# A change to a kernel

A Trainium2 kernel in raw Bass. Each change is traced through the code before it is run; then its result is given, and at the end why.

## The inputs

From the reference program:

~~~python
D_MODEL = 2048
BATCH = 1
SEQ = 512
DEPTH = 2
DEC_BATCH = 8
DEC_SEQ = 4
PAST_LEN = 2048
PAGE_SIZE = 128
WINDOW = 128
ATT_HEAD_DIM = 64
ATT_Q_HEADS = D_MODEL // ATT_HEAD_DIM
ATT_KV_HEADS = 8
ATT_GROUP = ATT_Q_HEADS // ATT_KV_HEADS
ATT_INNER = ATT_Q_HEADS * ATT_HEAD_DIM
ATT_KV_WIDTH = ATT_KV_HEADS * ATT_HEAD_DIM
ATT_BLOCK = WINDOW
ATT_IN_COLS = ATT_INNER + 2 * ATT_KV_WIDTH + ATT_INNER
M_HEADS = 8
M_DV = D_MODEL // M_HEADS
M_DK = M_DV // 2
M_QK_WIDTH = M_HEADS * M_DK
M_INNER = M_HEADS * M_DV
M_CHUNK = 64
M_IN_COLS = 2 * M_QK_WIDTH + 3 * M_INNER + 2 * M_HEADS
N_ATT_LAYERS = (DEPTH + 1) // 2
N_MLSTM_LAYERS = DEPTH // 2
NORM_EPS = 1e-6
kernel_name = "hybrid_swa_sink_mlstm_sandwich_adaln_step"
_drawn_inputs = setup_inputs
def setup_inputs(seed: int = 0) -> dict:
    key = jax.random.key(seed)
    ks = jax.random.split(key, 24)
    f32 = jnp.float32
    w_buf = min(WINDOW, PAST_LEN)
    nrm = lambda k, shape, s=1.0: (jax.random.normal(k, shape, f32) * s).astype(f32)
    b_if_i = nrm(ks[18], (N_MLSTM_LAYERS, M_HEADS), 0.1)
    b_if_f = jnp.broadcast_to(jnp.linspace(3.0, 6.0, M_HEADS, dtype=f32), (N_MLSTM_LAYERS, M_HEADS)) \
        + nrm(ks[19], (N_MLSTM_LAYERS, M_HEADS), 0.1)
    return {
        "x_prompt": nrm(ks[0], (BATCH, SEQ, D_MODEL)),
        "x_sample": nrm(ks[1], (DEC_BATCH, DEC_SEQ, D_MODEL)),
        "c_prompt": nrm(ks[2], (BATCH, D_MODEL)),
        "c_sample": nrm(ks[3], (DEC_BATCH, D_MODEL)),
        "cache_k": nrm(ks[4], (N_ATT_LAYERS, DEC_BATCH, w_buf, ATT_KV_HEADS, ATT_HEAD_DIM)),
        "cache_v": nrm(ks[5], (N_ATT_LAYERS, DEC_BATCH, w_buf, ATT_KV_HEADS, ATT_HEAD_DIM)),
        "state_C": nrm(ks[6], (N_MLSTM_LAYERS, DEC_BATCH, M_HEADS, M_DK, M_DV)),
        "state_n": nrm(ks[7], (N_MLSTM_LAYERS, DEC_BATCH, M_HEADS, M_DK)),
        "state_m": nrm(ks[8], (N_MLSTM_LAYERS, DEC_BATCH, M_HEADS)),
        "w_ada": nrm(ks[9], (DEPTH, D_MODEL, 3 * D_MODEL), 0.5 * D_MODEL ** -0.5),
        "b_ada": nrm(ks[10], (DEPTH, 3 * D_MODEL), 0.02),
        "g_pre": 1.0 + nrm(ks[11], (DEPTH, D_MODEL), 0.02),
        "g_post": 1.0 + nrm(ks[12], (DEPTH, D_MODEL), 0.02),
        "w_in_attn": nrm(ks[13], (N_ATT_LAYERS, D_MODEL, ATT_IN_COLS), D_MODEL ** -0.5),
        "sinks": nrm(ks[14], (N_ATT_LAYERS, ATT_Q_HEADS), 0.5),
        "w_out_attn": nrm(ks[15], (N_ATT_LAYERS, ATT_INNER, D_MODEL), ATT_INNER ** -0.5),
        "w_in_mlstm": nrm(ks[16], (N_MLSTM_LAYERS, D_MODEL, M_IN_COLS), D_MODEL ** -0.5),
        "b_if_mlstm": jnp.concatenate([b_if_i, b_if_f], axis=-1),
        "g_head_mlstm": 1.0 + nrm(ks[20], (N_MLSTM_LAYERS, M_HEADS, M_DV), 0.02),
        "w_out_mlstm": nrm(ks[17], (N_MLSTM_LAYERS, M_INNER, D_MODEL), M_INNER ** -0.5),
    }
def setup_inputs(seed=0):
    import zlib
    import numpy as np
    out = dict(_drawn_inputs(seed))
    spreads = {}
    factors = {'g_post': 5.008, 'g_head_mlstm': 8.0}
    for name, (base, spread) in spreads.items():
        noise = np.random.default_rng([zlib.crc32(name.encode()), seed]).standard_normal(out[name].shape)
        drawn = base * np.exp(spread * noise) if base else spread * noise
        out[name] = __import__('jax').numpy.asarray(drawn.astype(out[name].dtype))
    for name, factor in factors.items():
        out[name] = (out[name] * factor).astype(out[name].dtype)
    return out
~~~

## The kernel

This version passes the check below. Parts that the changes do not touch are left out, as marked.

~~~python
from contextlib import ExitStack
import numpy as np
import concourse.bass as bass
from concourse import mybir
F32 = mybir.dt.float32
F32R = mybir.dt.float32r
ALU = mybir.AluOpType
ACT = mybir.ActivationFunctionType
AX = mybir.AxisListType.X
ds = bass.ds
P = 128
D = 2048
# ... lines 13 to 15 left out
TS = NB * ND
T = TP + TS
# ... lines 18 to 21 left out
GR = 4
# ... lines 23 to 34 left out
PHASES = [("ada0", 1, "A" * 8), ("l0p", 1, L0P), ("l0", GR - 1, L0K), ("l0z", 1, L0Z), ("out0", 1, "Y" * KT), ("gate", 1, "G"),
# ... lines 36 to 64 left out
def constants():
# ... lines 66 to 71 left out
    for m in range(GR):
        for half in range(2):
            c[:, C_SLS + 2 * m + half] = slopes[8 * m + 4 * (p // 64) + 2 * (p // 32 % 2) + half]
# ... lines 75 to 117 left out
A0 = offsets([("q", 4 * TP), ("qs", P), ("kT", P + T), ("kS", P + T), ("vT", T), ("vtok", TP),
              ("vks", 256), ("kout", P), ("ckraw", 1024), ("cv", 1024), ("ckT", 1024), ("ckS", 1024),
              ("soft", 1540), ("negd", 768), ("negs", 1056)])
# ... lines 121 to 125 left out
def val(base, per, it, k=0):
    r, c = it
    n = base + c * per + k
    return n if r is None else r * per + n
# ... lines 130 to 133 left out
        self.eng, self.sem, self.base, self.k, self.it, self.per = eng, sem, 0, 0, (None, 0), 0
# ... lines 135 to 139 left out
        self.base, self.k, self.it, self.per = self.base + self.k, 0, (reg, 0), per
    def leave(self, iters):
        assert self.k == self.per, f"a loop body has {self.k} steps, not {self.per}"
        self.base, self.k, self.it, self.per = self.base + iters * self.per, 0, (None, 0), 0
def trunk(nc, x_prompt, x_sample, c_prompt, c_sample, cache_k, cache_v, state_C, state_n, state_m,
# ... lines 145 to 147 left out
    with ExitStack() as ctx:
# ... lines 149 to 155 left out
        raw = [sb(f"raw{i}", [P, D]) for i in range(2)]
        w_hi = [sb(f"w_hi{i}", [P, D], F32R) for i in range(2)]
        w_lo = [sb(f"w_lo{i}", [P, D], F32R) for i in range(2)]
        cT = sb("cT", [P, KT * NSEQ + 32 - NSEQ])
        modT = sb("modT", [P, 96, NSEQ])
        misc = sb("misc", [P, T])
        gT = sb("gT", [P, 80])
        fix = sb("fix", [P, C_FIX])
        nsink = sb("nsink", [P, QH + 8])
        st = sb("st", [P, 40])
        warm = sb("warm", [P, 1])
        arena = sb("arena", [P, ARENA])
        PJ = ctx.enter_context(nc.psum_tensor("PJ", [P, 4, 512], F32))
        MX = ctx.enter_context(nc.psum_tensor("MX", [P, 4, 512], F32))
        def area(table, name):
            a, n = table[name]
            return arena[:, a:a + n]
        ident = fix[:, C_ID:C_ID + P]
        ones = fix[:, C_ONE:C_ONE + P]
        xw = area(XW, "x").rearrange("p (k t) -> p k t", k=KT)
        xflat = area(XW, "x")
        sqb = area(XW, "sq").rearrange("p (a t) -> p a t", a=2)
        rB = area(XW, "r")
        hsc = area(XW, "hs").rearrange("p (k t) -> p k t", k=4)
        x_rows = [raw[0][:, :], raw[1][:, :], area(XW, "hs")]
        gvec = area(XW, "vec")[0:80, :]
        c_rows = area(XW, "x")[0:NSEQ, 0:D]
        c_tanh = area(XW, "x")[0:NSEQ, D:2 * D]
        u_raw = [area(UW, f"strip{i}") for i in range(RING)]
        q0 = area(A0, "q").rearrange("p (j t) -> p j t", j=4)
        qS = area(A0, "qs")
        kT, kS = area(A0, "kT"), area(A0, "kS")
# ... lines 188 to 194 stand in the diff
        soft = area(A0, "soft")
        SPs = soft[:, 0:1056]
        PB = 2 * P + 1
        PP = [soft[:, 2 * PB * i:2 * PB * i + 2 * PB].rearrange("p (b k) -> p b k", b=2) for i in range(2)]
        PT = [soft[:, 1028:1540], misc[:, 0:TP]]
        negd, negs = area(A0, "negd"), area(A0, "negs")
        q1, k1, v1 = area(A1, "q"), area(A1, "k"), area(A1, "v").rearrange("p (a t) -> p a t", a=2)
        hsq = v1
        vt1 = area(A1, "vtok").rearrange("p (c e) -> p c e", c=4)
        wk = area(A1, "wk").rearrange("p (c e) -> p c e", c=4)
        wks = area(A1, "wks").rearrange("p (c e) -> p c e", c=2)
        ksv, wbh = area(A1, "ksv"), area(A1, "wbh")
        ks, vs = ksv[:, 0:P], ksv[:, P:3 * P]
        GP = slice(64, 64 + MH)
        Rt, RBt = area(A1, "R"), area(A1, "RB")
        R = [Rt[32 * j:32 * j + MH, :] for j in range(3)]
        RB = [RBt[32 * j:32 * j + MH, :] for j in range(3)]
        RS = area(A1, "RS").rearrange("p (j t) -> p j t", j=3)
        O3 = fix[:, C_O3:C_O3 + 3 * MH].rearrange("p (j h) -> p j h", j=3)
        S = area(A1, "S").rearrange("p (c e) -> p c e", c=4)
        nn = area(A1, "n")
        Dm = area(A1, "D")
        qa, qn, emt = area(A1, "qa"), area(A1, "qn"), area(A1, "emt")
        hh = area(A1, "h").rearrange("p (a t) -> p a t", a=2)
        aB = area(A1, "h")[:, 0:TP]
        cs = area(A1, "cs").rearrange("p (b e) -> p b e", b=NB)
        sB = area(A1, "sb").rearrange("p (j t) -> p j t", j=3)
        Ds = area(A1, "Ds")
        Uc, wc = area(A1, "Uc"), area(A1, "wc")
        wb = area(A1, "wb").rearrange("p (h b) -> p h b", h=MH)
        wbq = area(A1, "wbq").rearrange("p (h c) -> p h c", h=MH)
        nsT = area(A1, "nsT").rearrange("p (b h) -> p b h", b=NB)
# ... lines 227 to 278 left out
        ck_in, cv_in = sem("ck_in"), sem("cv_in")
        ck_ready, ck_done = sem("ck_ready"), sem("ck_done")
        ss_ready, smax_ready, sexp_ready, sp_ready = (sem("ss_ready"), sem("smax_ready"),
                                                      sem("sexp_ready"), sem("sp_ready"))
        ts_ready, pts_done, pvs_ready = sem("ts_ready"), sem("pts_done"), sem("pvs_ready")
# ... lines 284 to 323 left out
        def unit_no(ph, it, e, j=0):
# ... lines 325 to 332 left out
        def landed_at(ph, it, e, j=0):
# ... lines 334 to 339 left out
        def pj(pair, parts=slice(0, P)):
# ... lines 341 to 361 left out
        def _(sp):
# ... lines 363 to 403 left out
            with sp.Fori(0, GR - 1) as r:
# ... lines 405 to 435 left out
            out_units("out0", wout[0], [(kv_stored, 32 + 64 * GR)])
# ... lines 437 to 451 left out
            for n, (kg, t) in enumerate(PIECES):
                sp.wait_ge(fin_a, n + 1)
                rows_, cols = (P if t < 4 else TS), slice(512 * kg, 512 * kg + 512)
# ... lines 455 to 460 left out
        def _(pool):
# ... lines 462 to 468 left out
            for t in range(5):
# ... lines 470 to 478 left out
                if t == 4:
                    pool.dma_start(nsink[:, 0:QH], sinks.broadcast_to([P, QH])).then_inc(sink_in, 16)
                    for a in range(2):
                        for bl in range(2):
                            src = sinks.rearrange("o (m a l h) -> (o a l) m h", m=GR, a=2, l=2)[2 * a + bl]
                            p0 = 64 * a + 32 * bl
                            for h in range(2):
                                dst = nsink[p0:p0 + 32, QH + 4 * h:QH + 4 * h + 4]
                                pool.dma_start(dst, src[:, h:h + 1].rearrange("m h -> h m").broadcast_to([32, GR]), **SLOW)\
                                    .then_inc(sink_in, 16)
            bias(1)
            for a in range(2, 8):
                bias(a)
            pool.wait_ge(xe_a, 10)
            pool.wait_ge(xe_d, 10)
            pool.wait_ge(a0_used, 29)
            for i in range(2):
                cut = slice(KT // 2 * T * i, KT // 2 * T * (i + 1))
                pool.dma_start(x_spill[:, cut], xflat[:, cut]).then_inc(spill0[i], 16)
            pool.wait_ge(spill0[1], 16)
            pool.wait_ge(h_ready, KT)
            pool.dma_start(area(A0, "negd"), const[:, C_NEGD:C_NEGD + 768]).then_inc(mask_in, 16)
            pool.dma_start(area(A0, "negs"), const[:, C_NEGS:C_NEGS + 1056]).then_inc(mask_in, 16)
            def caches(g):
                pool.dma_start(ckraw, cache_k[0].rearrange("b w h d -> w b (h d)")[:, :, ds(g * P, P)])\
                    .then_inc(ck_in, 16)
                pool.dma_start(cv, cache_v[0].rearrange("b w h d -> w b (h d)")[:, :, ds(g * P, P)])\
                    .then_inc(cv_in, 16)
            def store_kv(it):
                r, c = it
                m = c if r is None else r + c
                pool.wait_ge(h_ready, KT)
                pool.wait_ge(tv_done, val(0, 4, it, 4))
                flat = "o b w h d -> (o b) w (h d)"
                pool.dma_start(nk_p.rearrange(flat)[0][:, ds(m * P, P)], kout).then_inc(kv_stored, 16)
                pool.dma_start(nv_p.rearrange(flat)[0][:, ds(m * P, P)], vtok[:, 384:512]).then_inc(kv_stored, 16)
                for dst, col in ((nv_s, 0), (nk_s, P)):
                    d = dst.rearrange(flat)[:, WIN - ND:WIN, ds(m * P, P)]
                    pool.dma_start(d, vks[0:TS, col:col + P]).then_inc(kv_stored, 16)
            caches(0)
            pool.dma_start(nk_s[0, :, 0:WIN - ND], cache_k[0, :, ND:WIN]).then_inc(kv_stored, 16)
            pool.dma_start(nv_s[0, :, 0:WIN - ND], cache_v[0, :, ND:WIN]).then_inc(kv_stored, 16)
            def l0_rest(it):
# ... lines 522 to 528 stand in the diff
            store_kv((None, GR - 1))
            pool.wait_ge(kv_stored, 32 + 64 * GR)
            pool.wait_ge(om_done, 1 + OM * GR)
            bias(8)
            with pool.Fori(0, 11) as r:
                group = fixed(pool, r + 9)
                pool.wait_ge(h_ready, KT)
                pool.wait_ge(mod_turned, group)
                pool.dma_start(brow, bada[:, ds(r * 512 + 9 * 512, 512)]).then_inc(bias_in, 16)
            pool.wait_ge(u_used, RING + 12 * STRIPS)
            pool.dma_start(xflat, x_spill).then_inc(reloaded, 16)
            pool.wait_ge(x_ready, KT)
            pool.dma_start(x_spill, xflat).then_inc(spilled, 16)
            pool.wait_ge(spilled, 16)
            pool.wait_ge(h_ready, 3 * KT)
            pool.dma_start(cm, const[:, C_CM:C_CM + 128]).then_inc(gl_in, 16)
            pool.dma_start(sm, const[:, C_SM:C_SM + 32]).then_inc(gl_in, 16)
            pool.dma_start(bm, const[:, C_BM:C_BM + 10]).then_inc(gl_in, 16)
            pool.dma_start(m0s, state_m[0].rearrange("b h -> h b"), **SLOW).then_inc(gl_in, 16)
            pool.dma_start(bif, b_if_mlstm.rearrange("o (g h) -> h (o g)", g=2), **SLOW).then_inc(gl_in, 16)
            pool.dma_start(nrow, state_n[0].rearrange("b h d -> (b h) d")).then_inc(gl_in, 16)
            C_in = state_C[0].rearrange("b h k e -> h k b e")
            C_out = nC_s[0].rearrange("b h k e -> h k b e")
            pool.dma_start(cs, C_in[0]).then_inc(cs_in, 16)
            pool.wait_ge(gate_done, 1)
            pool.dma_start(nm_p.rearrange("o b h -> h (o b)"), R[2][:, TP - 1:TP], **SLOW).then_inc(Sp_out, 16)
            pool.dma_start(nm_s[0].rearrange("b h -> h b"), R[2][:, TP:T].rearrange("p (b t) -> p b t", t=ND)[:, :, 3], **SLOW)\
                .then_inc(out_done, 16)
            def states(it, more):
                r, c = it
                h = c if r is None else r + c
                pool.wait_ge(gate_done, 1)
                pool.wait_ge(S_done, val(0, 1, it, 1))
# ... lines 562 to 589 left out
        def _(pe):
            mm, tr = pe.matmul, pe.transpose
            def ada_products(ph, it, e, mid=None):
                acc = ada_ps(e)[:, 0, :]
                for q in range(4):
                    u = 4 * e + q
                    pe.wait_ge(a0_in[u % 4], 16 * (u // 4 + 1))
                    for j in range(4):
                        last = mm(acc[32 * j:32 * j + 32, :], c_cols(4 * q + j),
# ... lines 599 to 602 left out
            def ada_turn(ph, it, e, n):
                pe.wait_ge(mod_copied, n + 1)
                pe.wait_ge(bias_in, n * 16 + 16)
                for j in range(4):
                    last = mm(ada_ps(e)[:, 1, 9 * j:9 * j + 9], misc[0:MROWS + 1, P * j:P * j + P],
# ... lines 608 to 615 left out
            def block(s, pair, points, h_base):
                if h_base == 2 * KT:
                    pe.wait_ge(hs_ready, 5)
                for k in range(KT):
# ... lines 620 to 623 left out
                    for n, (w, h) in enumerate(((hi, h_hi), (hi, h_lo), (lo, h_hi))):
                        for f in range(2):
                            last = mm(PJ[:, 2 * pair + f, 0:HT], w, h[:, k, HT * f:HT * f + HT],
# ... lines 627 to 631 left out
            def early(e, g):
# ... lines 633 to 637 left out
                for k in range(4 * g, 4 * g + 4):
# ... lines 639 to 641 left out
                    for n, (w, h) in enumerate(((hi, h_hi), (hi, h_lo), (lo, h_hi))):
                        for f in range(2):
                            last = mm(PJ[:, 2 * pair + f, 0:HT], w, h[:, k, HT * f:HT * f + HT],
# ... lines 645 to 667 left out
            def sums(base, blocks=range(KT)):
                for k in blocks:
                    pe.wait_ge(sq_made, base + k + 1)
                    for f in range(2):
                        last = mm(MX[:, f, 0:HT], ones, sqb[:, k % 2, HT * f:HT * f + HT],
# ... lines 673 to 675 left out
            for e in range(8):
# ... lines 677 to 679 left out
                    pe.wait_ge(ms_ready, 1)
                def between(j, e=e):
                    if j == 1 and e:
                        ada_turn("ada0", it0, e - 1, e - 1)
                    if (e, j) in X_AT:
                        turn_x(X_AT[e, j])
                    if (e, j) == (2, 3):
                        pe.wait_ge(sq_used, KT)
                        for f in range(2):
                            last = mm(MX[:, f, 0:HT], ones, rB[:, HT * f:HT * f + HT], start=True, stop=True)
                        last.then_inc(s0_ready, 1)
                    if (e, j) in EARLY_AT:
                        early(*EARLY_AT[e, j])
                ada_products("ada0", it0, e, between)
            ada_turn("ada0", it0, 7, 7)
            early(0, 3)
            early(1, 3)
            def kv_turn(m):
                pe.wait_ge(freed["a"], val(FREED0["a"]["l0p"], 6, m, 6))
                pe.wait_ge(om_done, val(1, OM, m))
                for c in range(4):
                    tr(MX[:, 0, P * c:P * c + P], vT[:, P * c:P * c + P], ident)
                tr(MX[:, 1, 0:P], kT[:, P + 384:P + 512], ident)
                tr(MX[0:TS, 1, P:2 * P], vT[:, TP:T], ident)
                tr(MX[0:TS, 1, 2 * P:3 * P], kT[:, P + TP:P + T], ident).then_inc(tv_ready, 1)
                pe.wait_ge(ck_in, val(0, 16, m, 16))
                for b in range(NB):
                    last = tr(MX[:, 2 + b // 4, P * (b % 4):P * (b % 4) + P], ckraw[:, b, :], ident)
                last.then_inc(ck_ready, 1)
            def sample_scores(m, half):
                if half == 0:
                    tv_all, ck_all = fixed(pe, val(0, 4, m, 4)), fixed(pe, val(0, 6, m, 6))
                    pe.wait_ge(pads, 2)
                    pe.wait_ge(tv_done, tv_all)
                    pe.wait_ge(ck_done, ck_all)
                hs = slice(64 * half, 64 * half + 64)
                for j in range(3):
                    for a in range(2):
                        ck, kk = (ckT, kT) if a == half else (ckS, kS)
                        rhs = ck[hs, 512 * j:512 * j + 512] if j < 2 else kk[hs, P + TP:P + T]
                        last = mm(MX[64 * a:64 * a + 64, j, 0:512 if j < 2 else TS], qS[hs, 64 * a:64 * a + 64], rhs,
                                  start=True, stop=True)
                last.then_inc(ss_ready, 1)
            def sample_turn(m, half):
                pe.wait_ge(sp_ready, val(0, 2, m, half + 1))
# ... lines 725 to 742 stand in the diff
            def scores(m, y):
                j, bp, _ = step(2 * y)
                if y:
                    pe.wait_ge(pmax_ready, val(0, 16, m, 2 * y))
                for bl in range(2):
                    b = 2 * bp + bl
                    for half in range(2):
                        hs = slice(64 * half, 64 * half + 64)
                        kk = kT if j // 2 == half else kS
                        last = mm(MX[:, half, 256 * bl:256 * bl + 256], q0[hs, j, P * b:P * b + P],
                                  kk[hs, P * b:P * b + 2 * P], start=True, stop=True)
                last.then_inc(sc_ready, 1)
            def p_turn(m, x):
                pe.wait_ge(pn_ready, val(0, 32, m, 2 * x + 2))
                if x % 2:
                    pe.wait_ge(pt_done, val(0, 16, m, x))
                for c in range(4):
                    last = tr(MX[:, 2, P * c:P * c + P], PP[x % 2][:, c // 2, P * (c % 2):P * (c % 2) + P], ident)
                last.then_inc(tr_ready, 1)
            def pv(m, y):
                j, bp, _ = step(2 * y)
                a = j // 2
                pe.wait_ge(pt_done, val(0, 16, m, 2 * y + 2))
                pe.wait_ge(om_done, val(1, OM, m, 2 * y + 4))
                for bl in range(2):
                    b = 2 * bp + bl
                    for kb in range(2):
                        if b == 0 and kb == 0:
                            continue
                        for half in range(2):
                            last = mm(MX[64 * half:64 * half + 64, 3, P * bl:P * bl + P],
                                      vtok[:, P * (b - 1 + kb) + 64 * a:P * (b - 1 + kb) + 64 * a + 64],
                                      PT[half][:, 256 * bl + P * kb:256 * bl + P * kb + P],
                                      start=(kb == 0 or b == 0), stop=(kb == 1))
                last.then_inc(pv_ready, 1)
            def attend(m, p):
# ... lines 779 to 791 stand in the diff
                    scores(m, (p - 10) // 2)
                if p >= 12 and p % 2 == 0:
                    p_turn(m, p - 11)
                if p >= 13 and p % 2:
                    pv(m, (p - 13) // 2)
            POINTS = (4, 8, 11, KT - 1)
            def layer0(ph, it, m):
                for e in range(2 if ph == "l0p" else 0, len(KINDS[ph])):
                    points = {}
                    for i, k in enumerate(POINTS):
                        p = attend_points(e, i)
                        if m is not None and p < ATT_POINTS:
                            points[k] = lambda p=p: attend(m, p)
                    entry(ph, it, e, points)
            layer0("l0p", it0, None)
            for g in range(GR - 1):
                layer0("l0", (None, g), (None, g))
            layer0("l0z", it0, (None, GR - 1))
            def strip(landed, j):
                at = fixed(pe, landed)
                pe.wait_ge(ct_ready, 1)
                pe.wait_ge(u_in[j], at)
                for i in range(4):
                    last = mm(MX[32 * i:32 * i + 32, 2, :], c_cols(4 * j + i), u_raw[j][:, 512 * i:512 * i + 512],
                              start=(j == 0), stop=(j == STRIPS - 1))
                last.then_inc(u_used, 1)
            def turn_group(n):
                pe.wait_ge(ct_ready, 1)
                pe.wait_ge(mod_copied, n + 1)
                pe.wait_ge(bias_in, n * 16 + 16)
                pe.wait_ge(mod_taken, n - 7)
                for j in range(4):
                    last = mm(MX[:, 3, 9 * j:9 * j + 9], misc[0:MROWS + 1, P * j:P * j + P],
                              fix[0:MROWS + 1, C_SEL:C_SEL + NSEQ], start=True, stop=True)
                last.then_inc(mod_turned, 1)
            def out_product(ph, h_base, n, extra={}):
# ... lines 828 to 845 left out
                for f in range(2):
                    last = mm(MX[:, f, 0:HT], ones, rB[:, HT * f:HT * f + HT], start=True, stop=True)
# ... lines 848 to 851 left out
            def gate_turn():
# ... lines 853 to 858 left out
                for j in range(4):
                    mm(MX[32 * j:32 * j + 32, 1, 32:40], Wr[:, TP:T], ident[GP, 64:72], start=True, stop=True)
                pe.wait_ge(gl_in, 96)
                tr(MX[:, 2, 0:64], nrow, ident[0:64, 0:64]).then_inc(gate_ps, 1)
            def memory(m, p):
                if p == 0:
# ... lines 865 to 870 left out
                    for j, src in enumerate((k1, v1[:, 0, :], v1[:, 1, :])):
                        for i in range(4):
                            last = mm(MX[32 * i:32 * i + 32, 3, P * j:P * j + P], src[:, TP:T], ident,
                                      start=True, stop=True)
                    last.then_inc(tr1_ready, 1)
                if p == 1:
# ... lines 877 to 879 left out
                    for c in range(4):
                        mm(MX[:, 0, P * c:P * c + P], k1[:, P * c:P * c + P], q1[:, P * c:P * c + P],
                           start=True, stop=True)
                    for j in range(3):
                        last = mm(MX[:, 1 + j, :], fix[32 * j:32 * j + MH, C_ONE:C_ONE + P], RB[j],
                                  start=True, stop=True)
                    last.then_inc(sc1_ready, 1)
                if p == 2:
# ... lines 888 to 890 left out
                    for c in range(4):
                        mm(MX[:, 1 + c // 2, DV * (c % 2):DV * (c % 2) + DV], wk[:, c, :], vt1[:, c, :],
                           start=True, stop=True)
                    for c in range(4):
                        mm(MX[:, 3, c:c + 1], wk[:, c, :], ones[:, 0:1], start=True, stop=True)
                    mm(MX[0:TS, 3, 64:64 + TS], k1[:, TP:T], q1[:, TP:T], start=True, stop=True)
                    mm(MX[:, 3, P:P + 3 * TS], ones[0:GP.stop, :], RS[0:GP.stop], start=True, stop=True)                        .then_inc(G_ready, 1)
                if p == 4:
                    pe.wait_ge(P_done, val(0, 1, m, 1))
                    pe.wait_ge(S_done, val(0, 1, m, 1))
                    for blk in range(2):
                        for c in range(4):
                            o = MX[:, blk, P * c:P * c + P]
                            mm(o, vt1[:, c, P * blk:P * blk + P], Dm[:, P * c:P * c + P],
                               start=True, stop=(c == 0))
                            if c:
                                mm(o, S[:, c - 1, P * blk:P * blk + P], qa[:, P * c:P * c + P],
                                   start=False, stop=True)
                    mm(MX[:, 2, :], ones, Dm[:, :], start=True, stop=False)
                    mm(MX[:, 2, P:TP], ones, qn[:, P:TP], start=False, stop=True).then_inc(num_ready, 1)
                if p == 5:
# ... lines 912 to 914 left out
                    for b in range(NB):
                        j, c = b % 4, b // 4
                        last = mm(MX[32 * j:32 * j + 32, 2, DV * c:DV * c + DV], qa[:, TP:T], cs[:, b, :],
                                  start=True, stop=True)
                    last.then_inc(qc_ready, 1)
                if p == 6:
                    pe.wait_ge(qg_done, val(0, 1, m, 1))
                    for blk in range(2):
                        o = MX[:, 3, TS * blk:TS * blk + TS]
                        mm(o, vs[0:TS, P * blk:P * blk + P], Ds[0:TS, :], start=True, stop=False)
                        for c in range(2):
                            mm(o, Dm[:, DV * c + P * blk:DV * c + P * blk + P], fix[:, C_SS + TS * c:C_SS + TS * c + TS],
                               start=False, stop=(c == 1))
                    mm(MX[:, 3, 64:64 + TS], ones[0:TS, :], Ds[0:TS, :], start=True, stop=False)
                    mm(MX[:, 3, 64:64 + TS], ones, qn[:, TP:T], start=False, stop=True)\
                        .then_inc(nums_ready, 1)
                if p == 7:
                    pe.wait_ge(hout_done, val(0, 1, m, 1))
                    for b in range(NB):
                        j, c = b % 4, b // 4
                        rows = slice(32 * j, 32 * j + TS)
                        last = mm(MX[:, j, DV * c:DV * c + DV], wks[rows, c, :], vs[rows, :], start=True, stop=True)
                    last.then_inc(cu_ready, 1)
                if p == 8:
                    pe.wait_ge(cnew_done, val(0, NB, m, NB))
                    pe.wait_ge(hsq_done, val(0, 2, m, 2))
                    mm(MX[:, 0, 0:NB], ks, wbh, start=True, stop=True)
                    for f in range(2):
                        for blk in range(2):
                            last = mm(MX[:, 1 + f, 0:HT], ones, hsq[:, blk, HT * f:HT * f + HT],
# ... lines 945 to 975 left out
        def _(act):
# ... lines 977 to 990 left out
            fn(cT[:, 0:KT * NSEQ], MX[:, 3, 0:KT * NSEQ], ACT.Copy).then_inc(ct_ready, 1)
            def round_hi(ph, it, e, j=0):
# ... lines 993 to 996 left out
                if ph == "gate":
                    fn(w_hi[s][:, :].rearrange("p (k a n) -> p k a n", k=KT, n=32)[:, :, 0:2, 0:8],
                       raw[s][:, 0:KT * 16].rearrange("p (k a n) -> p k a n", k=KT, n=8),
                       ACT.Copy).then_inc(hi_done, 1)
                    return
                fn(w_hi[s][:, :], raw[s][:, :], ACT.Copy).then_inc(hi_done, 1)
            def mod_copy(n):
# ... lines 1004 to 1006 left out
                fn(misc[0:MROWS, 0:512], ada_ps(n)[0:MROWS, 0, :], ACT.Copy).then_inc(mod_copied, 1)
# ... lines 1008 to 1018 left out
            def modulate(l, n):
                act.wait_ge(hs_done, 4 + l)
                fn(h_hi[:, :, TP:T], obuf[:, :, TP:T], ACT.Copy).then_inc(hs_hi, 1)
# ... lines 1022 to 1029 left out
            def split_out(blocks):
                for k in blocks:
                    fn(h_hi[:, k, :], obuf[:, k, :], ACT.Copy).then_inc(hh_hi, 1)
            def x_out(t):
# ... lines 1034 to 1036 left out
                for b in range(2):
                    fn(xw[:, 4 * b:4 * b + 4, P * t:P * t + n],
                       MX[:, b, 0:4 * n].rearrange("p (k t) -> p k t", k=4), ACT.Copy).then_inc(xe_a, 1)
            def modulate_group(g):
                act.wait_ge(hs_done, g + 1)
                fn(h_hi[:, 4 * g:4 * g + 4, TP:T], obuf[:, 4 * g:4 * g + 4, TP:T], ACT.Copy)\
# ... lines 1043 to 1053 left out
            act.wait_ge(xe_a, 10)
            act.wait_ge(xe_d, 10)
            squares(0)
            mod_copy(1)
            root(1)
            modulate_group(0)
            mod_copy(2)
            round_hi("l0p", it0, 0)
            round_hi("l0p", it0, 1)
            mod_copy(3)
            modulate_group(1)
            mod_copy(4)
            mod_copy(5)
            modulate_group(2)
            mod_copy(6)
            mod_copy(7)
            modulate_group(3)
            act.wait_ge(spill0[0], 16)
            def attend(m, p):
                if p == 0:
                    act.wait_ge(spill0[1], 16)
                    act.wait_ge(tv_ready, val(0, 1, m, 1))
                    act.wait_ge(kv_stored, val(32, 64, m))
                    fn(vtok, MX[:, 0, :], ACT.Copy).then_inc(tv_done, 1)
                    fn(kout, MX[:, 1, 0:P], ACT.Copy).then_inc(tv_done, 1)
                    fn(vks[0:TS, 0:P], MX[0:TS, 1, P:2 * P], ACT.Copy).then_inc(tv_done, 1)
                    fn(vks[0:TS, P:2 * P], MX[0:TS, 1, 2 * P:3 * P], ACT.Copy).then_inc(tv_done, 1)
                if p in (2, 5):
                    half = p // 3
                    act.wait_ge(smax_ready, val(0, 2, m, half + 1))
                    fn(SPs, SPs, ACT.Exp, bias=st[:, 1:2], accum_out=st[:, 2:3]).then_inc(sexp_ready, 1)
                    fn(st[:, 4:5], st[:, 3:4], ACT.Exp).then_inc(sexp_ready, 1)
# ... lines 1086 to 1093 stand in the diff
                    r, c = m
                    g = c if r is None else r + c
                    for x in (p - 12, p - 11):
                        if x >= 0:
                            act.wait_ge(tr_ready, val(0, 16, m, x + 1))
                            fn(PT[x % 2], MX[:, 2, :], ACT.Copy).then_inc(pt_done, 1)
                        if x + 2 < 16:
                            head = g * 8 + (2 * ((x + 2) // 4) + x % 2)
                            fn(PP[x % 2][:, :, 2 * P:PB], nsink[:, ds(head, 1)].unsqueeze(1).broadcast_to([P, 2, 1]),
                               ACT.Copy, scale=-1.0).then_inc(sink_set, 1)
                    for x in (p - 10, p - 9):
                        if x < 16:
                            o = 8 + 16 * (x % 2)
                            act.wait_ge(pmax_ready, val(0, 16, m, x + 1))
                            for bl in range(2):
                                pb = PP[x % 2][:, bl, :]
                                fn(pb, pb, ACT.Exp, bias=st[:, o + bl:o + 1 + bl],
                                   accum_out=st[:, o + 6 + bl:o + 7 + bl]).then_inc(pexp_ready, 1)
            def empty0(ph, it, m, e):
                kinds = KINDS[ph]
                kind, pair, n = kinds[e], pair_of(ph, e), kinds[:e].count(kinds[e])
                act.wait_ge(w_used, ended(ph, it, e))
                r, c = it
                if kind == "Z" and (ph == "l0" or e < 2):
                    block = L0Z_BLOCKS[e] if ph == "l0z" else r * 4 + (4 * c + n)
                    fn(obuf[:, ds(block, 1), :].rearrange("p o (a t) -> p (o a) t", a=2), pj(pair),
# ... lines 1120 to 1126 stand in the diff
                if kind == "Q":
                    if m is not None:
                        act.wait_ge(sc_ready, val(0, 8, m, 2 * n + 2))
                        act.wait_ge(ss_ready, val(0, 2, m, 2))
                    sc = float(HD) ** -0.5
                    chain(fn(q0[:, n, 0:HT], PJ[:, 2 * pair, 0:HT], ACT.Copy, scale=sc))
                    chain(fn(q0[:, n, HT:TP], PJ[:, 2 * pair + 1, 0:TP - HT], ACT.Copy, scale=sc))
                    fn(qS[:, TS * n:TS * n + TS], PJ[:, 2 * pair + 1, TP - HT:HT], ACT.Copy,
                       scale=sc).then_inc(freed["a"], 1)
                if kind == "K":
                    if m is not None:
                        act.wait_ge(sc_ready, val(0, 8, m, 8))
                    chain(fn(two(kT[:, P:]), pj(pair), ACT.Copy))
                    chain(fn(two(kS[0:64, P:]), pj(pair, slice(64, 128)), ACT.Copy))
                    fn(two(kS[64:128, P:]), pj(pair, slice(0, 64)), ACT.Copy).then_inc(freed["a"], 1)
                if kind == "V":
                    fn(two(vT), pj(pair), ACT.Copy).then_inc(freed["a"], 1)
            def layer0(ph, it, m):
                size = len(KINDS[ph])
                for e in range(size + 1):
                    if e:
                        empty0(ph, it, m, e - 1)
                        if m is not None:
                            attend(m, attend_points(e - 1, 3))
                    if e < size:
                        if ph != "l0p" or e:
                            round_hi(ph, it, e + 1)
                        if m is not None:
                            for i in range(3):
                                attend(m, attend_points(e, i))
            layer0("l0p", it0, None)
            LOOP_A = 4 * 2 + 2
            with act.Fori(0, GR - 1) as r:
                chain.enter(r, LOOP_A)
                layer0("l0", (r, 0), (r, 0))
            chain.leave(GR - 1)
            layer0("l0z", it0, (None, GR - 1))
            act.wait_ge(om_done, 1 + OM * GR)
# ... lines 1165 to 1168 left out
            def out_product(ph, clear=()):
                def empty(k, used, blk):
# ... lines 1171 to 1175 left out
                    fn(obuf[:, ds(blk, 1), :].rearrange("p o (a t) -> p (o a) t", a=2), pj(pair),
                       ACT.Copy).then_inc(freed["a"], 1)
                def ahead(k, r):
# ... lines 1179 to 1181 left out
                    fn(w_hi[s][:, :], raw[s][:, :], ACT.Copy).then_inc(hi_done, 1)
                for seg in SEGS[ph]:
                    for r, i, k in blocks_of(act, ph, seg):
# ... lines 1185 to 1188 left out
                        else:
# ... lines 1190 to 1193 left out
                            fn(misc[0:MROWS, 0:512], MX[0:MROWS, 2, :], ACT.Copy).then_inc(mod_copied, 1)
# ... lines 1195 to 1209 left out
            fn(two(LI), pj(pair_of("gate", 0), slice(0, 8)), ACT.Copy).then_inc(gate_a, 1)
            fn(two(LF), pj(pair_of("gate", 0), slice(32, 40)), ACT.Copy).then_inc(freed["a"], 1)
# ... lines 1212 to 1219 left out
            def memory(m, p):
                r, c = m
                h = c if r is None else r + c
                if p == 0:
                    act.wait_ge(tr1_ready, val(0, 1, m, 1))
                    for j in range(2):
                        fn(vt1[:, :, P * j:P * j + P], MX[:, 1 + j, :].rearrange("p (c e) -> p c e", c=4),
                           ACT.Copy).then_inc(vt_done, 1)
                    fn(ksv, MX[:, 3, 0:3 * P], ACT.Copy).then_inc(vt_done, 1)
                if p == 1:
                    act.wait_ge(sc1_ready, val(0, 1, m, 1))
                    fn(aB, MX[:, 2, :], ACT.Copy).then_inc(ab_done, 1)
# ... lines 1232 to 1236 left out
                if p == 2:
                    act.wait_ge(G_ready, val(0, 1, m, 1))
                    fn(sB, MX[:, 3, P:P + 3 * TS].rearrange("p (j t) -> p j t", j=3), ACT.Copy).then_inc(sb_done, 1)
# ... lines 1240 to 1245 left out
                if p == 5:
                    act.wait_ge(qc_ready, val(0, 1, m, 1))
                    act.wait_ge(hp_done, val(0, 1, m, 1))
                    fn(Dm, MX[:, 2, :], ACT.Copy).then_inc(qg_done, 1)
# ... lines 1250 to 1258 left out
            def empty1(it, m, e, seen):
# ... lines 1260 to 1268 left out
                if kind in "QKV":
# ... lines 1270 to 1275 left out
                    fn(two(dst), pj(pair), ACT.Copy,
# ... lines 1277 to 1305 left out
            for n, (kg, t) in enumerate(PIECES):
# ... lines 1307 to 1310 left out
                fn(raw[n // 4 % 2][0:w, 512 * (n % 4):512 * (n % 4) + 512], MX[0:w, n % 4, :], ACT.Copy)\
                    .then_inc(fin_a, 1)
        @block.vector
        def _(dve):
# ... lines 1315 to 1407 left out
            def scale_group(g):
                ks = slice(4 * g, 4 * g + 4)
# ... lines 1410 to 1421 left out
            def shift_group(g):
                ks = slice(4 * g, 4 * g + 4)
# ... lines 1424 to 1452 left out
            split_lo("l0p", it0, 1)
            mod_empty("ada0", 3, 3)
            shift_group(1)
            for g in (2, 3):
                mod_empty("ada0", 2 * g, 2 * g)
                scale_group(g)
                mod_empty("ada0", 2 * g + 1, 2 * g + 1)
                shift_group(g)
            dve.wait_ge(sink_in, 16 * 9)
            chain(ts(nsink[:, :], nsink[:, :], -1.0, None, ALU.mult))
            dve.wait_ge(spill0[0], 16)
            dve.wait_ge(h_ready, KT)
            dve.memset(kT[:, 0:P], 0.0).then_inc(pads, 1)
            dve.memset(kS[:, 0:P], 0.0).then_inc(pads, 1)
            def soft_sample(m, half):
                r, c = m
                g = c if r is None else r + c
                dve.wait_ge(mask_in, 32)
                dve.wait_ge(ss_ready, val(0, 2, m, half + 1))
                slope = fix[:, ds(g * 2 + (C_SLS + half), 1)]
                nsk = nsink[:, ds(g + (QH + 4 * half), 1)]
                chain(stt(SPs[:, 0:1024], negs[:, 0:1024], slope, MX[:, 0:2, :].rearrange("p a t -> p (a t)"),
                          ALU.mult, ALU.add))
                chain(stt(SPs[:, 1024:1056], negs[:, 1024:1056], slope, MX[:, 2, 0:TS], ALU.mult, ALU.add))
                chain(dve.tensor_reduce(st[:, 0:1], SPs, AX, ALU.max, negate=True))
                chain(tt(st[:, 1:2], st[:, 0:1], nsk, ALU.min))
                tt(st[:, 3:4], st[:, 1:2], nsk, ALU.subtract).then_inc(smax_ready, 1)
            def norm_sample(m, half):
                dve.wait_ge(sexp_ready, val(0, 4, m, 2 * half + 2))
                chain(tt(st[:, 5:6], st[:, 2:3], st[:, 4:5], ALU.add))
                chain(dve.reciprocal(st[:, 6:7], st[:, 5:6]))
                ts(SPs, SPs, st[:, 6:7], 0.5, ALU.mult, ALU.mult).then_inc(sp_ready, 1)
# ... lines 1485 to 1491 stand in the diff
                cp(obuf[hs, ds(g * 4 + 2, 2), TP:T], MX[hs, 3, 64:P].rearrange("p (k t) -> p k t", k=2))\
                    .then_inc(om_done, 1)
            def soft(m, x):
                r, c = m
                g = c if r is None else r + c
                j, bp, half = x // 4, x // 2 % 2, x % 2
                pb, o = PP[x % 2], 8 + 16 * (x % 2)
                dve.wait_ge(sc_ready, val(0, 8, m, x // 2 + 1))
                if x >= 2:
                    dve.wait_ge(tr_ready, val(0, 16, m, x - 1))
                head = g * 8 + (2 * j + half)
                chain(stt(pb[:, :, 0:2 * P], negd[:, 256 * bp:256 * bp + 512].rearrange("p (b k) -> p b k", b=2),
                          fix[:, ds(head + C_SLP, 1)], MX[:, half, :].rearrange("p (b k) -> p b k", b=2),
                          ALU.mult, ALU.add))
                dve.wait_ge(sink_set, val(0, 16, m, x + 1))
                dve.tensor_reduce(st[:, o:o + 2], pb, AX, ALU.max, negate=True).then_inc(pmax_ready, 1)
            def norm(m, x):
                pb, o = PP[x % 2], 8 + 16 * (x % 2)
                dve.wait_ge(pexp_ready, val(0, 32, m, 2 * x + 2))
                chain(dve.reciprocal(st[:, o + 12:o + 14], st[:, o + 6:o + 8]))
                for bl in range(2):
                    q = pb[:, bl, 0:2 * P]
                    ts(q, q, st[:, o + 12 + bl:o + 13 + bl], 0.5, ALU.mult, ALU.mult).then_inc(pn_ready, 1)
            def gate_prompt(m, x):
                r, c = m
                g = c if r is None else r + c
                j, bp, half = x // 4, x // 2 % 2, x % 2
                dve.wait_ge(pv_ready, val(0, 8, m, x // 2 + 1))
                hs = slice(64 * half, 64 * half + 64)
                ob = obuf[hs, ds(g * 4 + j, 1), 256 * bp:256 * bp + 256].rearrange("p o t -> p (o t)")
                if j < 2:
                    tt(ob, ob, MX[hs, 3, 0:256], ALU.mult).then_inc(om_done, 1)
                else:
                    cp(ob, MX[hs, 3, 0:256]).then_inc(om_done, 1)
            def attend(m, p):
                if p == 0:
                    dve.wait_ge(ck_ready, val(0, 1, m, 1))
                    for j in range(2):
                        cols = slice(512 * j, 512 * j + 512)
                        cp(ckT[:, cols], MX[:, 2 + j, :]).then_inc(ck_done, 1)
# ... lines 1532 to 1539 left out
                if 10 <= p < 26 and p % 2 == 0:
                    soft(m, p - 10)
                    soft(m, p - 9)
# ... lines 1543 to 1551 left out
            def gated_z(e):
                dve.wait_ge(th_done, 2 * (GR - 1) + e + 1)
# ... lines 1554 to 1556 left out
                dve.wait_ge(om_done, 1 + OM * (GR - 1 if L0Z_BLOCKS[e] < 12 else GR))
                ob = obuf[:, L0Z_BLOCKS[e], :]
                tt(ob, ob, t, ALU.mult).then_inc(zg_done, 1)
            def layer0(ph, it, m):
                r, c = it
                size, nz = len(KINDS[ph]), 0
                for e in range(size + 1):
                    if e:
                        if ph == "l0z" and e > 2:
                            gated_z(e - 1)
                        elif KINDS[ph][e - 1] == "Z":
                            block = L0Z_BLOCKS[nz] if ph == "l0z" else r * 4 + (4 * c + nz)
                            nth = 2 * (GR - 1) + nz + 1 if ph == "l0z" else val(0, 2, it, nz + 1)
# ... lines 1570 to 1581 left out
            with dve.Fori(0, GR - 1) as r:
                chain.enter(r, LOOP_D)
                layer0("l0", (r, 0), (r, 0))
            chain.leave(GR - 1)
            layer0("l0z", it0, (None, GR - 1))
            dve.wait_ge(zg_done, 8)
            dve.wait_ge(om_done, 1 + OM * GR)
# ... lines 1589 to 1655 left out
            def gates():
# ... lines 1657 to 1667 left out
                for ch in range(4):
                    cc = slice(P * ch, P * ch + P)
# ... lines 1670 to 1676 left out
            def gate_maxima():
# ... lines 1678 to 1681 left out
                for ch in range(4):
                    cc = slice(P * ch, P * ch + P)
# ... lines 1684 to 1793 left out
            def empty1(it, e, seen):
# ... lines 1795 to 1798 left out
                if kind == "Z":
                    empty_z("l1", it, e, h * 2 + seen, val(4 * GR, 4, it, order))
                if kind == "O":
                    dve.wait_ge(th_done, val(4 * GR, 4, it, order))
# ... lines 1803 to 1859 left out
~~~

## The check

Each version is built for the chip and then run in the instruction-level simulator with its race detector on. The run must end, and the outputs must be finite and agree with the reference within bounds. A version can fail by a data race, a semaphore race, a deadlock, NaN or inf, wrong values, a read of memory that it has not written, or a refusal by the build. The simulator fills memory that was never written with NaN and refuses most reads of bytes that still belong to an earlier tile. The race detector takes semaphore waits and drains, with what follows from them, as order. Queue order serves between TensorE's matmuls and transposes, except in the row-tile case below; on another engine it does not order a compute instruction's write after an earlier compute instruction's read, whatever the distance. It also counts as data races, when nothing orders them, two engines on one PSUM bank and 32-partition quadrant, reads included; two matmuls from different row tiles of one tiling mode into one bank and quadrant; and two Pool instructions in which different Q7 cores both read or both write the same 16 partitions, the cores being counted from each operand's start partition. A wait on an engine's compute instruction covers its earlier compute instructions. Most reads of SBUF or PSUM bytes last written under another tensor's name are refused, padding included.

## Change 1, to the kernel above

~~~diff
--- before.py
+++ after.py
@@ -188,7 +188,8 @@
         vT, vtok = area(A0, "vT"), area(A0, "vtok")
         vks, kout = area(A0, "vks"), area(A0, "kout")
         ckraw = area(A0, "ckraw").rearrange("p (b c) -> p b c", b=NB)
-        PTs, PTn = area(A0, "ckraw"), area(A0, "soft")[0:TS, 1056:1184]
+        PTs = [area(A0, "ckraw"), area(A0, "ckT")]
+        PTn = [area(A0, "soft")[0:TS, 1056 + P * half:1184 + P * half] for half in range(2)]
         cv = area(A0, "cv").rearrange("p (b c) -> p b c", b=NB)
         ckT, ckS = area(A0, "ckT"), area(A0, "ckS")
         tz = [ckT[:, 0:T], ckS[:, 0:T]]
@@ -522,7 +523,7 @@
                 store_kv(it)
                 r, c = it
                 pool.wait_ge(h_ready, KT)
-                pool.wait_ge(pvs_ready, val(0, 2, it, 2))
+                pool.wait_ge(pvs_ready, val(0, 1, it, 1))
                 caches(r + (c + 1))
             with pool.Fori(0, GR - 1) as r:
                 l0_rest((r, 0))
@@ -725,18 +726,18 @@
                 for b in range(NB):
                     tr(MX[:, b // 4, P * (b % 4):P * (b % 4) + P], SPs[:, P * b:P * b + P], ident)
                 tr(MX[0:TS, 2, 0:P], SPs[:, 1024:1056], ident).then_inc(ts_ready, 1)
-            def sample_pv(m, half):
-                pe.wait_ge(pts_done, val(0, 4, m, 2 * half + 2))
-                if half == 0:
-                    pe.wait_ge(cv_in, val(0, 16, m, 16))
-                out = slice(64 * half, 64 * half + 64)
+            def sample_pv(m):
+                pe.wait_ge(pts_done, val(0, 4, m, 4))
+                pe.wait_ge(cv_in, val(0, 16, m, 16))
+                o = [[MX[64 * half:64 * half + 64, 3, 64 * a:64 * a + 64] for a in range(2)] for half in range(2)]
                 for a in range(2):
-                    o = MX[out, 3, 64 * a:64 * a + 64]
                     for b in range(NB):
-                        mm(o, cv[:, b, 64 * a:64 * a + 64], PTs[:, P * b + 64 * a:P * b + 64 * a + 64],
-                           start=(b == 0), stop=False)
-                    last = mm(o, vks[0:TS, 64 * a:64 * a + 64], PTn[:, 64 * a:64 * a + 64],
-                              start=False, stop=True)
+                        for half in range(2):
+                            mm(o[half][a], cv[:, b, 64 * a:64 * a + 64], PTs[half][:, P * b + 64 * a:P * b + 64 * a + 64],
+                               start=(b == 0), stop=False)
+                    for half in range(2):
+                        last = mm(o[half][a], vks[0:TS, 64 * a:64 * a + 64], PTn[half][:, 64 * a:64 * a + 64],
+                                  start=False, stop=True)
                 last.then_inc(pvs_ready, 1)
             def step(x):
                 return x // 4, x // 2 % 2, x % 2
@@ -779,13 +780,11 @@
                 if p == 0:
                     kv_turn(m)
                 if p in (2, 5):
-                    if p == 5:
-                        sample_pv(m, 0)
                     sample_scores(m, p // 3)
                 if p in (4, 8):
                     sample_turn(m, p // 8)
                 if p == 9:
-                    sample_pv(m, 1)
+                    sample_pv(m)
                 if p >= 12 and p % 2 == 0:
                     p_turn(m, p - 12)
                 if 10 <= p < 26 and p % 2 == 0:
@@ -1086,8 +1085,8 @@
                 if p in (4, 8):
                     half = p // 8
                     act.wait_ge(ts_ready, val(0, 2, m, half + 1))
-                    fn(PTs, MX[:, 0:2, :].rearrange("p a t -> p (a t)"), ACT.Copy).then_inc(pts_done, 1)
-                    fn(PTn, MX[0:TS, 2, 0:P], ACT.Copy).then_inc(pts_done, 1)
+                    fn(PTs[half], MX[:, 0:2, :].rearrange("p a t -> p (a t)"), ACT.Copy).then_inc(pts_done, 1)
+                    fn(PTn[half], MX[0:TS, 2, 0:P], ACT.Copy).then_inc(pts_done, 1)
                 if p == 10:
                     act.wait_ge(ts_ready, val(0, 2, m, 2))
                 if 10 <= p < ATT_POINTS and p % 2 == 0:
@@ -1120,7 +1119,7 @@
                        ACT.Tanh, scale=0.5).then_inc(th_done, 1)
                 elif kind == "Z":
                     if e < 4:
-                        act.wait_ge(ss_ready, 2 * GR)
+                        act.wait_ge(pvs_ready, GR)
                     else:
                         act.wait_ge(zg_done, e - 3)
                     fn(two(tz[e % 2]), pj(pair), ACT.Tanh, scale=0.5).then_inc(th_done, 1)
@@ -1485,7 +1484,7 @@
             def gate_sample(m, half):
                 r, c = m
                 g = c if r is None else r + c
-                dve.wait_ge(pvs_ready, val(0, 2, m, half + 1))
+                dve.wait_ge(pvs_ready, val(0, 1, m, 1))
                 hs = slice(64 * half, 64 * half + 64)
                 ob = obuf[hs, ds(g * 4, 2), TP:T]
                 tt(ob, ob, MX[hs, 3, 0:64].rearrange("p (k t) -> p k t", k=2), ALU.mult).then_inc(om_done, 1)
~~~

### Trace

1. Hunks in order.
   - Views: `PTs` becomes two views, `ckraw` and `ckT`. `PTn` becomes two, soft columns 1056:1184 and 1184:1312.
   - Pool: the wait before `caches` becomes pvs_ready `val(0, 1, it, 1)`.
   - PE: `sample_pv` runs once, does both halves into MX bank 3, and waits pts_done 4 and cv_in.
   - PE `attend`: `sample_pv(m, 0)` at p=5 goes, and the call at p=9 does both halves.
   - ACT p=4, 8: copies go to `PTs[half]`, `PTn[half]`.
   - ACT `empty0`, l0z Z entries: ss_ready 8 becomes pvs_ready GR=4.
   - DVE `gate_sample`: waits pvs_ready `val(0, 1, m, 1)`.

2. Sizes of the views. `ckraw` and `ckT` have 1024 columns each, as the 8 blocks of 128 need. `soft` has 1540 columns, so 1312 fits. Nothing is allocated, and all views lie in `arena`, one tensor name. The matmul operands stay in SBUF and the outputs in PSUM, so they are legal.

3. Is ckT still read as keys when ACT overwrites it at p=8? Its last key readers are `sample_scores(m, 1)` at PE p=5. ACT waits ts_ready `val(0, 2, m, 2)`, incremented by PE's transpose at p=8. A wait on that instruction covers the earlier matmuls, so the overwrite is ordered.

4. Is PTs[1] overwritten too early by the next group? In the next group DVE's `cp(ckT[:, cols], ...)` waits ck_ready m+2. PE issues that in `kv_turn(m+1)`, after `sample_pv(m)`, which had waited for pts_done 4. That orders both the read and ACT's write before DVE's write. `ckraw` is refilled by Pool after pvs_ready 1, 2, 3 on successive trips, and the single increment now covers both halves.

5. PTn[1] at soft 1184:1312 overlaps PT[0] (1028:1540). ACT's first PT[0] write, at p=12, waits tr_ready 1, issued by PE after `sample_pv` at p=9. `SPs` ends at 1056, so DVE's half 1 writes miss PTn[0]. PTn[1] written at p=8 of the next group comes after that group's ts_ready, hence after PE's last `pv` of the old group. These overlaps are ordered.

6. Bank 3 accumulation in `sample_pv`. For b=0 the order is half 0 start, half 1 start. The outputs lie in partitions 0:64 and 64:128, different quadrants. The Trainium skill's PSUM page says first_mm clears only the bank and quadrants written, so the halves do not clear each other. For a=1, start clears the bits of the a=0 columns, but a=0 has already closed with stop=True, and no later matmul adds to it. The values hold. All matmuls contract from partition 0: row counts are 128 for cv and TS=32 for vks. The 128-row and 32-row forms already ended each group, and they add in the same order per half.

7. Does l0z hang on pvs_ready 4? Each of four groups makes one increment. `attend_points` is in lines left out; with four points per entry and p as 4e+i, ACT's p=8 comes before `empty0` of e=2, which in any case waits for the end of PE's entry 2, where p=9 has run. No cycle follows on that reading.

8. DVE's call places for `gate_sample` are left out. Placed before `norm_sample(m, 1)`, it would close a cycle through sp_ready, ts_ready and pts_done. The printed lines cannot show this.

9. The removed call at PE p=5 took a wait with it. Before the change, PE at p=5 ran `sample_pv(m, 0)` first, with `pe.wait_ge(pts_done, val(0, 4, m, 2))`, and only then `sample_scores(m, 1)`. Now `sample_scores(m, 1)` comes first. Its waits stand under `if half == 0:`, so half 1 has none.
   What it writes: `MX[64 * a:64 * a + 64, j, ...]` for j = 0, 1, 2, all four quadrants of banks 0, 1 and 2 (bank 2 columns 0:32).
   What was there: `sample_turn(m, 0)` at p=4 wrote 8 transposes into banks 0 and 1 and one into `MX[0:TS, 2, 0:P]`, then ts_ready 1. ACT then reads `MX[:, 0:2, :]` and `MX[0:TS, 2, 0:P]`, incrementing pts_done to 1 and 2.

10. Could another wait between PE's p=4 and p=5 order ACT's reads first? For group 0: PE waits sp_ready 1 at p=4, a DVE increment made before the transposes, so it says nothing of ACT's copies. Then come weight products. If p=4 and p=5 are two points of entry 1 (k=4 and k=8), the hi weights for entry 1 were rounded by ACT in trip e=0: `round_hi(ph, it, e + 1)` stands before the trip's attends and works one entry ahead. ACT's p=4 copies come in trip e=1, after that. So hi_done for entry 1 does not cover them. DVE's lo halves cannot follow them through any printed wait either. Part of `block` is left out, but its per-k needs are operands and the PJ pair, made before the entry runs.

11. The middle group and the last repeat it: in group m=2, ts_ready 5 lets ACT read, while pts_done 10 was the old guard; now PE next waits on pts_done only at p=9, for 12. In group 3 the missing guard is 14 and the next wait is for 16. The matmul may write the bank while ACT reads it. The Trainium skill's PSUM page calls a TensorE write against a ScalarE read in one bank and quadrant a collision; even spaced apart in time, nothing orders PE's overwrite after ACT's read.

12. Weighing. The new homes of the half 1 probabilities are ordered by ts_ready, pvs_ready and ck_ready, and the accumulation is right. The DVE placement remains unseen and is only a possible hang. The unguarded overwrite of MX banks 0 to 2 at p=5 follows from printed code in every group, and comes first. The forecast is a data race between PE's second scores and ACT's copies of the first half's transposes.

Verdict before the run: it fails with a data race (chance of passing: 6 in 100).

### Result

The version failed with a data race.

~~~text
PsumBankConflict: PSUM bank conflict (core 0): PE WRITE(MX) and the earlier Activation READ(MX) both use PSUM bank 4, partitions 0-31, and nothing orders them: the earlier instruction is Activation instruction #97 and engine PE is only synchronized with Activation instructions through #94.
Prior Instruction I-16163 : ACT Activation wait:S[ts_ready]>=R[Activation_tmp_16140] out=[dt.float32@arena_set+4960:[[12520, 128], [1, 1024]]] in=[dt.float32@MX_set:[[2048, 128], [1, 1024]], 0, 1, 0] func=ActivationFunctionType.Copy  update:S[pts_done]++1
Current Instruction I-2237 :  PE Matmult out=[dt.float32@MX_set:[[2048, 64], [1, 512]]] in=[dt.float32@arena_set+809312:[[12520, 64], [1, 512]], dt.float32@arena_set+803328:[[12520, 64], [1, 64]]] start_tensor_calc=True stop_tensor_calc=True tile_size=(64, 64) tile_position=(64, 0) 
~~~

## Trying a fix

Step 9 found it: the Matmult of 512 columns on 64 partitions is `sample_scores(m, 1)`, and Activation #97 is the 1024-column copy into `PTs[half]` for half 0. PE knows Activation only through #94. The repair must restore the wait for pts_done 2 at p=5.

~~~diff
--- before.py
+++ after.py
@@ -781,4 +781,6 @@
                     kv_turn(m)
                 if p in (2, 5):
+                    if p == 5:
+                        pe.wait_ge(pts_done, val(0, 4, m, 2))
                     sample_scores(m, p // 3)
                 if p in (4, 8):
~~~

The wait makes both half 0 copies, `PTs[0]` and `PTn[0]`, finish before the half 1 scores overwrite banks 0 to 2, in every group. It stood at this place before the change, so it adds no cycle. The merged `sample_pv(m)` stays at p=9. The main risk is a hidden hang: if the left-out DVE lines call `gate_sample(m, 0)` before `norm_sample(m, 1)`, pvs_ready never comes. Chance of passing: 70 in 100.

The patched version passed the check.

The run confirms that the restored wait orders ACT's half 0 copies before the half 1 scores, and that the hang feared in the left-out DVE lines does not occur in the simulator; the patched version was not run on a chip. The patch cures the fault. It keeps the merged `sample_pv(m)` and gives up only the freedom to start the half 1 scores before those copies end. The same wait could stand in `sample_scores` for half 1.

## Why change 1 failed

The deciding rule comes from the message and from the Trainium skill's PSUM page: a TensorE write against a ScalarE read in one bank and quadrant is a collision, and the data read can be wrong. Before the change, the `pts_done` wait inside the p=5 call of `sample_pv` also protected the scores after it. On a chip the result could be wrong, also by scores replacing the transposed probabilities before they are copied; the version was not run on a chip.

The trace in hindsight. The forecast was right, and by the real cause. Step 9 decided it, and step 11's counts recompute: old guards 10 and 14, next waits 12 and 16. Step 10 rested on an assumed `attend_points` and on left-out parts of `block`; the message confirms its finding. Steps 7 and 8 rested on left-out call places. The patched version passes with only the added wait, so neither possible hang occurs in the simulator, and the overlaps of steps 3 to 5 and the accumulation of step 6 pass there too.

To carry over. When a call is moved later or merged with another, list every wait inside it and check which following instructions on the same engine relied on that wait, here the matmuls that reuse PSUM banks another engine is still copying out.
